# A change to a kernel

A Trainium2 kernel in Tile. Each change is traced through the code before it is run; then its result is given, and at the end why.

## The inputs

From the reference program:

~~~python
D_MODEL = 1024
BATCH = 1
SEQ = 512
DEPTH = 2
HEAD_DIM = 64
A_HEADS = 16
A_WIDTH = A_HEADS * HEAD_DIM
DILATED_PAIRS = ((128, 1), (512, 4), (2048, 16))
B_HEADS = D_MODEL // (2 * HEAD_DIM)
B_QK_WIDTH = 2 * B_HEADS * HEAD_DIM
B_V_DIM = 2 * HEAD_DIM
B_WIDTH = B_HEADS * B_V_DIM
IN_WIDTHS = (A_WIDTH, A_WIDTH, A_WIDTH, A_WIDTH,
             B_QK_WIDTH, B_QK_WIDTH, B_WIDTH, B_WIDTH,
             D_MODEL, D_MODEL)
IN_TOTAL = sum(IN_WIDTHS)
ROPE_THETA = 500000.0
ROPE_DIM = HEAD_DIM // 4
Q_BLOCK = 128
RMS_EPS = 1e-6
SUBLN_EPS = 1e-5
NEG = -1e30
kernel_name = 'hybrid_dilated_diff_gated_trunk'
_drawn_inputs = setup_inputs
def setup_inputs(seed: int = 0) -> dict:
    key = jax.random.key(seed)
    ks = jax.random.split(key, 16)
    f32 = jnp.float32
    x = jax.random.normal(ks[0], (BATCH, SEQ, D_MODEL), f32)
    norm_w = 1.0 + 0.02 * jax.random.normal(ks[1], (DEPTH, D_MODEL), f32)
    w_in = jax.random.normal(ks[2], (DEPTH, D_MODEL, IN_TOTAL), f32) * D_MODEL ** -0.5
    lambda_q1 = 0.1 * jax.random.normal(ks[3], (DEPTH, HEAD_DIM), f32)
    lambda_k1 = 0.1 * jax.random.normal(ks[4], (DEPTH, HEAD_DIM), f32)
    lambda_q2 = 0.1 * jax.random.normal(ks[5], (DEPTH, HEAD_DIM), f32)
    lambda_k2 = 0.1 * jax.random.normal(ks[6], (DEPTH, HEAD_DIM), f32)
    subln_w = 1.0 + 0.02 * jax.random.normal(ks[7], (DEPTH, B_V_DIM), f32)
    w_proj_a = jax.random.normal(ks[8], (DEPTH, A_WIDTH, D_MODEL), f32) * A_WIDTH ** -0.5
    w_proj_b = jax.random.normal(ks[9], (DEPTH, B_WIDTH, D_MODEL), f32) * B_WIDTH ** -0.5
    w_out = jax.random.normal(ks[10], (DEPTH, D_MODEL, D_MODEL), f32) * D_MODEL ** -0.5
    final_norm_w = 1.0 + 0.02 * jax.random.normal(ks[11], (D_MODEL,), f32)
    return {'x': x, 'norm_w': norm_w, 'w_in': w_in,
            'lambda_q1': lambda_q1, 'lambda_k1': lambda_k1,
            'lambda_q2': lambda_q2, 'lambda_k2': lambda_k2,
            'subln_w': subln_w, 'w_proj_a': w_proj_a, 'w_proj_b': w_proj_b,
            'w_out': w_out, 'final_norm_w': final_norm_w}
def setup_inputs(seed=0):
    import zlib
    import numpy as np
    out = dict(_drawn_inputs(seed))
    spreads = {}
    factors = {'norm_w': 3.663, 'subln_w': 8.0, 'final_norm_w': 2.828}
    for name, (base, spread) in spreads.items():
        noise = np.random.default_rng([zlib.crc32(name.encode()), seed]).standard_normal(out[name].shape)
        drawn = base * np.exp(spread * noise) if base else spread * noise
        out[name] = jnp.asarray(drawn.astype(out[name].dtype))
    for name, factor in factors.items():
        out[name] = (out[name] * factor).astype(out[name].dtype)
    return out
~~~

## The kernel

This version passes the check below. Parts that the changes do not touch are left out, as marked.

~~~python
import math
from contextlib import ExitStack
import numpy as np
import concourse.bass as bass
import concourse.tile as tile
from concourse import mybir
from concourse._compat import with_exitstack
F32 = mybir.dt.float32
F32R = mybir.dt.float32r
AF = mybir.ActivationFunctionType
OP = mybir.AluOpType
PSUM = bass.MemoryType.PSUM
DRAM = bass.MemoryType.DRAM
P = 128
T = 512
D = 1024
NB = 8
DEPTH = 2
HD = 64
SCALE = HD ** -0.5
BIG = 1e30
SWAP = [(i ^ 8) if i < 16 else i for i in range(32)]
def bits(ap):
    return ap.bitcast(F32)
@with_exitstack
def trunk_kernel(ctx: ExitStack, tc: tile.TileContext, x, xtok, ws, norm_w, subln_w, final_w, lams, negb, rope,
                 ident_in, out):
    nc = tc.nc
    fix = ctx.enter_context(tc.tile_pool(name="fix", bufs=1))
    blk = ctx.enter_context(tc.tile_pool(name="blk", bufs=32))
    wpool = ctx.enter_context(tc.tile_pool(name="wpool", bufs=3))
    att = ctx.enter_context(tc.tile_pool(name="att", bufs=2))
    tmp = ctx.enter_context(tc.tile_pool(name="tmp", bufs=10))
    small = ctx.enter_context(tc.tile_pool(name="small", bufs=4))
    psj = ctx.enter_context(tc.tile_pool(name="psj", bufs=3, space=PSUM))
    pss = ctx.enter_context(tc.tile_pool(name="pss", bufs=2, space=PSUM))
    pst = ctx.enter_context(tc.tile_pool(name="pst", bufs=2, space=PSUM))
    pso = ctx.enter_context(tc.tile_pool(name="pso", bufs=1, space=PSUM))
    dram = ctx.enter_context(tc.tile_pool(name="dram", bufs=1, space=DRAM))
    x1_dram = dram.tile([4, P, 2, T], F32, name="x1_dram")
    pa_dram = dram.tile([DEPTH, 4, P, D], F32, name="pa_dram")
    g_dram = dram.tile([DEPTH, 2, 4, P, D], F32, name="g_dram")
    v_dram = dram.tile([DEPTH, 2, 8, P, 4, P], F32, name="v_dram")
    yb_dram = dram.tile([DEPTH, 6, P, 2, T], F32, name="yb_dram")
    def b4(name):
        return blk.tile([P, 2, T], F32R, tag="b4", name=name)
    def f4(name):
        return blk.tile([P, 2, T], F32, tag="b4", name=name)
    def t2(name):
        return tmp.tile([P, T], F32, tag="t2", name=name)
    chunks, loads = plan()
    preps, need, first_prep, first_load = [], [], [], []
    n = 0
    for c, ch in enumerate(chunks):
        first_prep.append(len(preps))
        first_load.append(n)
        if ch[0] == "S":
            preps += [(c, i) for i in range(14)]
            need += [n + k for k in (3, 4, 4, 4, 5, 6, 6, 6)] + [n + 8] * 6
            n += 8
        else:
# ... lines 62 to 64 left out
            n += m
    raw, whi, wlo = {}, {}, {}
    n_load = [0]
    n_prep = [0]
    quarters = {}
    def load_to(i):
        while n_load[0] < min(i, len(loads)):
            j = n_load[0]
            if loads[j][0] == "add":
                n_load[0] += 1
                continue
            raw[j] = f4(f"raw{j}")
            to = raw[j].rearrange("p a t -> p (a t)")
            nc.sync.dma_start(to, ws[j])
            n_load[0] += 1
    def split(j, src):
        whi[j] = wpool.tile([P, 1024], F32R, tag="whi", name=f"whi{j}")
        wlo[j] = wpool.tile([P, 1024], F32R, tag="wlo", name=f"wlo{j}")
        nc.scalar.activation(whi[j], src, AF.Copy)
        nc.vector.tensor_tensor(wlo[j], src, bits(whi[j]), OP.subtract)
    def flat(t):
        return t.rearrange("p a t -> p (a t)")
    def sum_of(c, name, p, of, add):
        t = quarters[c, name, p] = f4(f"{name}_{c}{p}")
        nc.scalar.activation(flat(t), flat(of), AF.Copy, scale=-1.0)
        nc.gpsimd.dma_start(out=flat(t), in_=add, accum_op=OP.add)
    def stage_S(c, p):
        l0 = first_load[c]
        load_to(l0 + p + 1)
        quarters[c, "11", p] = raw.pop(l0 + p)
        sum_of(c, "T1", p, quarters[c, "11", p], ws[l0 + 6 + p])
    def prep_S(j, c, i):
        l0, q, p = first_load[c], quarters, i % 2
        if i < 2:
            q[c, "22", p] = raw.pop(l0 + 2 + p)
        elif i in (6, 7):
            q[c, "21", p] = raw.pop(l0 + 4 + p)
        name = ("11", "T1", "T2", "21", "T3", "22", "21")[i // 2]
        split(j, flat(q[c, name, p]))
        if i < 2:
            sum_of(c, "T3", p, q[c, "22", p], ws[l0 + 6 + p])
        elif i < 4:
            q[c, "T2", p] = f4(f"T2_{c}{p}")
            nc.vector.tensor_tensor(q[c, "T2", p], q[c, "T1", p], q[c, "22", p], OP.subtract)
        elif i in (8, 9):
            nc.vector.tensor_tensor(q[c, "21", p], q[c, "21", p], q[c, "T2", p], OP.add)
    def prep_to(i):
        while n_prep[0] <= min(i, len(preps) - 1):
            j = n_prep[0]
            c, k = preps[j]
# ... lines 115 to 117 left out
            else:
                split(j, flat(raw.pop(first_load[c] + k)))
            n_prep[0] += 1
            load_to(need[min(j + 3, len(need) - 1)])
            if j + 2 < len(preps):
                c, k = preps[j + 2]
                if chunks[c][0] == "S" and k < 2:
                    stage_S(c, k)
    chunk_no = [0]
    def next_chunk(what):
        c = chunk_no[0]
        chunk_no[0] += 1
        assert chunks[c][1] == what, (chunks[c], what)
        return c, first_prep[c]
    nw = fix.tile([P, DEPTH, NB], F32, name="nw")
    nc.sync.dma_start(nw, norm_w)
    ident = fix.tile([P, P], F32, name="ident")
    sw_in = fix.tile([P, DEPTH], F32, name="sw_in")
    nbt = fix.tile([P, 2, T], F32, name="nbt")
    ct = fix.tile([P, T], F32, name="ct")
    st = fix.tile([P, T], F32, name="st")
    rb = fix.tile([P, T], F32, name="rb")
    mhalf = fix.tile([P, 4], F32, name="mhalf")
    nc.vector.memset(mhalf, -0.5)
    pt0 = fix.tile([P, 2, 512], F32R, name="pt0")
    pt1 = fix.tile([P, 2, 640], F32R, name="pt1")
    pt2 = fix.tile([P, 2, 256], F32R, name="pt2")
    nc.gpsimd.memset(bits(pt1[:, :, 0:128]), 0.0)
    st_ = {"y": {}, "z": {}, "v": {}, "qk": {}}
    def h_block(layer, k, src):
        if k % 2 == 0 and (layer, k // 2) not in st_["hf"]:
            st_["hf"][layer, k // 2] = f4(f"hf{layer}{k // 2}")
        f = st_["hf"][layer, k // 2][:, k % 2]
        nc.scalar.activation(f, src, AF.Copy, scale=nw[:, layer, k:k + 1])
        h = b4(f"h{layer}_{k}")
        nc.vector.tensor_copy(h[:, 0], f)
        nc.vector.tensor_tensor(h[:, 1], f, bits(h[:, 0]), OP.subtract)
        st_["hnew"][k] = h
    LO, HI = slice(0, 256), slice(256, 512)
# ... lines 157 to 171 left out
    def h_split(layer, names):
        for name in names:
            for j in range(2):
                t = st_["sf"][name, j].rearrange("p k t -> p (k t)")
                s = b4(f"{name}_{layer}{j}")
                nc.scalar.activation(s[:, 0], t, AF.Copy)
                nc.vector.tensor_tensor(s[:, 1], t, bits(s[:, 0]), OP.subtract)
                st_["s"][name, j] = s
    def inv_sqrt(r, ps, scale, eps):
        nc.vector.tensor_scalar(r, ps[:, 0:4], scale, eps, OP.mult, OP.add)
        nc.gpsimd.tensor_tensor(r, r, mhalf, OP.pow)
    def square(layer, tb, c, src):
        if "ss" not in st_:
            st_["ss"] = small.tile([P, 2, 4], F32, tag="ssum", name=f"ss{layer}", bufs=2)
        ss = st_["ss"]
        scr = tmp.tile([P, T], F32, tag="t2", name=f"scr{layer}{tb}{c}")
        nc.scalar.activation(scr, src, AF.Square, accum_out=ss[:, c, tb:tb + 1])
    def rstd_cols():
        ss = st_.pop("ss")
        r = small.tile([P, 4], F32, tag="rstd", name="rstd", bufs=2)
        nc.vector.tensor_tensor(r, ss[:, 0], ss[:, 1], OP.add)
        inv_sqrt(r, r, 1.0 / D, 1e-6)
        st_["rcol"] = r
    def layer_tables():
        ps = pst.tile([P, T], F32, tag="t", name="ps_rb")
        for tb in range(4):
            nc.tensor.transpose(ps[:, tb * P:(tb + 1) * P], st_["rcol"][:, tb:tb + 1].to_broadcast([P, P]), ident)
        nc.scalar.activation(rb, ps, AF.Copy)
        nc.gpsimd.tensor_tensor(ct, rb, ct, OP.mult)
        nc.gpsimd.tensor_tensor(st, rb, st, OP.mult)
    def proj_T(what, rhs, evac, pool=None, tag="pj"):
        steps = []
        c, j0 = next_chunk(what)
        hold = {}
        def step(b, k):
            if b == 0 and k == 0:
                prep_to(j0 + 2)
            if k == 0:
                hold[b] = (pool or psj).tile([P, T], F32, tag=tag, name=f"pj{c}_{b}")
# ... lines 211 to 222 left out
        return steps
    def tok3(ps, hh, hl, wi, o, n, first, last):
        w_h, w_l = whi[wi][:, o:o + n], wlo[wi][:, o:o + n]
        nc.tensor.matmul(ps, hh, w_h, start=first, stop=False, skip_group_check=True)
        nc.tensor.matmul(ps, hh, w_l, start=False, stop=False, skip_group_check=True)
        nc.tensor.matmul(ps, hl, w_h, start=False, stop=last, skip_group_check=True)
    def proj_V(what, lhs, evac):
        steps = []
        c, j0 = next_chunk(what)
        hold = {}
        def step(tb, k):
            if tb == 0 and k == 0:
                prep_to(j0 + 2)
            if k == 0:
                hold[tb] = psj.tile([P, T], F32, tag="pj", name=f"pv{c}_{tb}")
            hb, t = lhs(k), slice(tb * P, tb * P + P)
            tok3(hold[tb][:, :256], hb[:, 0, t], hb[:, 1, t], j0 + k // 4, 256 * (k % 4), 256, k == 0, k == 7)
            if tb == 3 and k == 3:
                prep_to(j0 + 3)
            if k == 7:
                evac(tb, hold.pop(tb))
        for tb in range(4):
            for k in range(8):
                steps.append((360, lambda tb=tb, k=k: step(tb, k)))
        return steps
    ring = [0]
    def bank(name):
        ring[0] += 1
        pool, tag = (psj, "pj") if ring[0] % 5 < 3 else (pss, "s")
        return pool.tile([P, T], F32, tag=tag, name=name)
    def proj_W(what, lhs, evac):
        steps = []
        c, j0 = next_chunk(what)
        hold = {}
        def step(k, tb):
            if tb == 0 and k % 2 == 0:
                prep_to(j0 + k // 2 + 2)
            if k == 0:
                hold[tb] = bank(f"pw{c}_{tb}")
            hb, t = lhs(k), slice(tb * P, tb * P + P)
            tok3(hold[tb], hb[:, 0, t], hb[:, 1, t], j0 + k // 2, 512 * (k % 2), 512, k == 0, k == 7)
            if k == 7:
                evac(tb, hold.pop(tb))
# ... lines 266 to 269 left out
    def proj_S(what, evac, hook=None):
        steps = []
        c, j0 = next_chunk(what)
        X, Y, Z, cp = {}, {}, {}, {}
        def operand(i, kk, a):
            if i in (0, 3, 6):
                hb = st_["h"][kk + (0, 4)[i > 0]]
                o = 128 * a + (256 if i == 6 else 0)
            else:
                hb = st_["s"][{1: "S1", 2: "S2", 4: "S3", 5: "S4"}[i], kk // 2]
                o = 256 * (kk % 2) + 128 * a
            return hb[:, 0, o:o + P], hb[:, 1, o:o + P]
        def keep(name, ps, a):
            cp[name, a] = t2(f"{name}_{c}{a}")
            nc.scalar.activation(cp[name, a], ps, AF.Copy)
        def add(name, ps, a):
            t = cp.pop((name, a))
            nc.vector.tensor_tensor(t, ps, t, OP.add)
            return t
        def done(i, a):
            if i == 0:
                keep("c1", X[a], a)
            elif i == 1:
                keep("c5", Y[a], a)
            elif i == 2:
                keep("c2", X[a], a)
            elif i == 3:
                evac(a, 0, add("c1", Z.pop(a), a))
            elif i == 4:
                evac(2 + a, 1, add("c5", X[a], a))
            elif i == 5:
                evac(a, 1, add("c2", Y.pop(a), a))
            else:
                evac(2 + a, 0, X.pop(a))
        def step(i, kk, a):
            if a == 0 and kk % 2 == 0:
                prep_to(j0 + 2 * i + kk // 2 + 2)
            if kk == 0:
                if i == 0:
                    X[a] = pss.tile([P, T], F32, tag="s", name=f"X{c}_{a}")
                elif i == 1:
                    Y[a] = psj.tile([P, T], F32, tag="pj", name=f"Y{c}_{a}")
                elif i == 3:
                    Z[a] = pst.tile([P, T], F32, tag="t", name=f"Z{c}_{a}")
                if hook:
                    hook(i, a)
            ps = (X, Y, X, Z, X, Y, X)[i][a]
            hh, hl = operand(i, kk, a)
            tok3(ps, hh, hl, j0 + 2 * i + kk // 2, 512 * (kk % 2), 512, kk == 0 and i in (0, 1, 3),
                 kk == 3 and i in (3, 5, 6))
            if kk == 3:
                done(i, a)
        for i in range(7):
            for kk in range(4):
                for a in range(2):
                    steps.append((683, lambda i=i, kk=kk, a=a: step(i, kk, a)))
        return steps
    def hrhs(k):
        return st_["h"][k]
    def move(to, of):
        nc.sync.dma_start(bits(to), bits(of))
    def ev_qk(key):
        def f(b, ps):
            sw = t2(f"sw{key}{b}")
            nc.vector.stream_shuffle(sw, ps, SWAP)
            r = t2(f"rot{key}{b}")
            nc.vector.tensor_tensor(r, ps, ct, OP.mult)
            nc.gpsimd.tensor_tensor(sw, sw, st, OP.mult)
            nc.vector.tensor_tensor(r, r, sw, OP.add)
            hl = b4(f"hl{key}{b}")
            f_ = -SCALE if b == 0 else 1.0
            nc.scalar.activation(hl[:, 1], r, AF.Copy, scale=f_)
            nc.vector.scalar_tensor_tensor(hl[:, 0], r, f_, bits(hl[:, 1]), OP.mult, OP.subtract)
            if b == 0:
                qx = b4(f"qx{key}")
                for half in range(2):
                    mine = slice(64 * half, 64 * half + 64)
                    move(qx[0:64, half], hl[mine, 1])
                    move(qx[64:128, half], hl[mine, 0])
                st_["qk"][key] = [qx]
            else:
                for half in range(2):
                    kx = b4(f"kx{key}{half}")
                    mine = slice(64 * half, 64 * half + 64)
                    move(kx[0:64], hl[mine])
                    move(kx[64:128, 0], hl[mine, 1])
                    move(kx[64:128, 1], hl[mine, 0])
                    st_["qk"][key].append(kx)
        return f
    def ev_v(layer, br):
        def f(tb, half, src):
            v = t2(f"v{layer}{br}{tb}{half}") if (tb >= 2 and half == 0) else src
            nc.scalar.activation(v, src, AF.Copy, scale=st_["rcol"][:, tb:tb + 1])
            to = v_dram[layer, br, 4 * half:4 * half + 4, :, tb].rearrange("u p c -> p u c")
            nc.sync.dma_start(to, v.rearrange("p (u c) -> p u c", u=4))
        return f
    def load_v(key, store):
        store["vf"] = t2(f"vf{key}").rearrange("p (t c) -> p t c", t=4)
        nc.sync.dma_start(store["vf"], v_dram[key[0], key[1], key[2]])
    def split_v(key, store):
        n = 2 if key[1] == 0 else 1
        f = store["vf"].rearrange("p t (h d) -> p t h d", h=n)
        v = b4(f"vt{key}")
        vv = flat(v).rearrange("p (t h s d) -> p t h s d", t=4, h=n, s=2)
        nc.scalar.activation(vv[:, :, :, 0], f, AF.Copy)
        nc.vector.tensor_tensor(vv[:, :, :, 1], f, bits(vv[:, :, :, 0]), OP.subtract)
        store["v"] = flat(v).rearrange("p (t c) -> p t c", t=4)
    def ev_gate(layer, which):
        def f(tb, half, src):
            g = t2(f"g{layer}{which}{tb}{half}") if (tb >= 2 and half == 0) else src
            nc.scalar.activation(g, src, AF.Sigmoid, scale=st_["rcol"][:, tb:tb + 1])
            nc.sync.dma_start(g_dram[layer, which, tb, :, T * half:T * half + T], g)
        return f
    def ev_z(key):
        def f(b, ps):
            if b == 0:
                st_["z"][key] = att.tile([P, 2, T], F32, tag="z", name=f"z{key}")
            z = st_["z"][key]
            nc.vector.tensor_tensor(z[:, b], ps, rb, OP.mult)
            if b == 1:
                nc.scalar.activation(z, z, AF.Silu)
        return f
    def s_steps(key, half, br, store):
        qx, kx = st_["qk"][key][0], st_["qk"][key][1 + half]
        mn = small.tile([P, 4], F32, tag="mn", name=f"mn{key}{half}")
        den = small.tile([P, 4], F32, tag="den", name=f"den{key}{half}")
        pr = store["p", half] = []
        store["den", half] = den
        def s(i):
            n = (i + 1) * P
            ps = pss.tile([P, T], F32, tag="s", name=f"s{key}{half}{i}")
            q = qx[:, half, i * P:(i + 1) * P]
            if i == 1:
                p = att.tile([P, n], F32, tag="p1", bufs=3, name=f"p{key}{half}1")
            else:
                if i == 0:
                    store["pt", half] = f4(f"p{key}{half}").rearrange("p a t -> p (a t)")
                c = (896, 0, 512, 0)[i]
                p = store["pt", half][:, c:c + n]
            bias = nbt[:, br, 384 - 128 * i:512]
            if i == 0:
                nc.tensor.matmul(ps[:, :2 * P], q, kx[:, :, :P], start=True, stop=True)
                nc.vector.tensor_tensor(p, ps[:, :P], bias, OP.add)
                bias = p
                ps = ps[:, P:]
            else:
                nc.tensor.matmul(ps[:, :n], q, kx[:, 0, :n], start=True, stop=False)
                nc.tensor.matmul(ps[:, :n], q, kx[:, 1, :n], start=False, stop=True)
            nc.vector.tensor_tensor_reduce(p, ps[:, :n], bias, 1.0, 3e38, OP.add, OP.min, mn[:, i:i + 1])
            nc.scalar.activation(p, p, AF.Exp, bias=mn[:, i:i + 1], scale=-1.0, accum_out=den[:, i:i + 1])
            pr.append(p)
        return [(520, lambda i=i: s(i)) for i in range(4)]
    def t_steps(key, pr):
        def t(which):
            ps = pst.tile([P, T], F32, tag="t", name=f"t{key}{which}")
            if which == 0:
                todo = [(0, i, i * P) for i in range(4)]
                n, dst = 512, pt0[:, :, 0:512]
            elif which == 1:
                todo = [(3, 3, 0)] + [(1, i, i * P) for i in range(1, 4)]
                n, dst = 512, pt1[:, :, 128:640]
            else:
                todo = [(2, 2, 0), (2, 3, P)]
                n, dst = 256, pt2[:, :, 0:256]
            for j, i, c in todo:
                nc.tensor.transpose(ps[:, c:c + P], pr[i][:, j * P:(j + 1) * P], ident)
            nc.scalar.activation(dst[:, 0], ps[:, :n], AF.Copy)
            nc.vector.tensor_tensor(dst[:, 1], ps[:, :n], bits(dst[:, 0]), OP.subtract)
        return [(440, lambda w=w: t(w)) for w in range(3)]
    def pt_rhs(j, s):
        return [pt0[:, s, 0:512], pt1[:, s, 256:640], pt2[:, s, 0:256], pt1[:, s, 0:256]][j]
    def pt_block(j, i, s):
        t, c = ((pt0, i * P), (pt1, 256 + (i - 1) * P), (pt2, (i - 2) * P), (pt1, P))[j]
        return t[:, s, c:c + P]
    COL = [0, 128, 256, 256]
    def a_pair(layer, u):
        key = (layer, 0, u)
        store = {}
        def norm(half):
            r = small.tile([P, 4], F32, tag="r", name=f"r{key}{half}")
            nc.vector.reciprocal(r, store["den", half])
            for i in range(4):
                p = store["p", half][i]
                nc.scalar.activation(p, p, AF.Copy, scale=r[:, i:i + 1])
        def pv(half):
            o = pso.tile([P, T], F32, tag="o", name=f"o{key}{half}")
            for n, j in enumerate((0, 1, 3, 2)):
                v = store["v"][:, j, P * half:P * half + P]
                for s in range(2):
                    nc.tensor.matmul(o[:, COL[j]:], v, pt_rhs(j, s), start=(n == 0 and s == 0), stop=(n == 3 and s == 1))
            if half == 0:
                store["y"] = t2(f"y{key}")
                mine, other = slice(0, 64), slice(64, 128)
            else:
                mine, other = slice(64, 128), slice(0, 64)
            c = t2(f"c{key}{half}")
            nc.scalar.activation(c[mine], o[other], AF.Copy)
            nc.vector.tensor_tensor(store["y"][mine], o[mine], c[mine], OP.add)
        def fin():
            y = b4(f"ya{key}")
            st_["y"][layer, 0, u] = y
            f = store["y"]
            nc.vector.tensor_tensor(f, f, st_["z"][layer, 0, u // 2][:, u % 2], OP.mult)
            nc.scalar.activation(y[:, 0], f, AF.Copy)
            nc.vector.tensor_tensor(y[:, 1], f, bits(y[:, 0]), OP.subtract)
        def scores(half):
            ss = s_steps(key, half, 0, store)
            if half == 0:
                load_v(key, store)
            else:
                ss = [(0, lambda: split_v(key, store))] + ss
            w, f = ss[-1]
            ss[-1] = (w, lambda: (f(), norm(half)))
            return ss
        def values(half):
            vv = t_steps((key, half), store["p", half]) + [(1200, lambda: pv(half))]
            return vv + [(0, fin)] if half else vv
        return scores, values
    def b_head(layer, u):
        key = (layer, 1, u)
        store = {}
        def comb():
            r = small.tile([P, 4], F32, tag="rb0", name=f"rb{key}")
            q = small.tile([P, 4], F32, tag="rb1", name=f"rq{key}")
            nc.vector.reciprocal(q, store["den", 1])
            nc.vector.reciprocal(r, store["den", 0])
            nc.vector.scalar_tensor_tensor(q, q, nlam[:, layer:layer + 1], store["den", 0], OP.mult, OP.mult)
            store["r"] = r
            for i in range(4):
                p, p2 = store["p", 0][i], store["p", 1][i]
                nc.vector.scalar_tensor_tensor(p, p2, q[:, i:i + 1], p, OP.mult, OP.add)
        def pv(half):
            ps = pso.tile([P, T], F32, tag="o", name=f"o{key}{half}")
            for n in range(2):
                i = 2 * half + n
                for j in range(i + 1):
                    v = store["v"][:, j]
                    for s in range(2):
                        nc.tensor.matmul(ps[:, 256 * n:256 * n + 256], pt_block(j, i, s), v,
                                         start=(j == 0 and s == 0), stop=(j == i and s == 1))
            if half == 0:
                store["o"] = tmp.tile([P, 4, P], F32, tag="t2", name=f"of{key}")
                store["ss"] = small.tile([P, 4], F32, tag="rs", name=f"rs{key}")
            o = store["o"][:, 2 * half:2 * half + 2]
            pp = ps.rearrange("p (n s d) -> p n s d", n=2, s=2)
            nc.scalar.activation(o, pp[:, :, 0], AF.Copy)
            nc.vector.tensor_tensor(o, pp[:, :, 1], o, OP.add)
            for n in range(2):
                i = 2 * half + n
                r = store["r"][:, i:i + 1]
                scr = small.tile([P, P], F32, tag="sqs", name=f"sqs{key}{i}", bufs=2)
                nc.scalar.activation(scr, o[:, n], AF.Square, scale=r, accum_out=store["ss"][:, i:i + 1])
        def rms():
            r = store["ss"]
            inv_sqrt(r, r, 1.0 / P, 1e-5)
        def scale():
            r = store["ss"]
            nc.vector.tensor_tensor(r, r, store["r"], OP.mult)
            o = store["o"]
            nc.vector.tensor_tensor(o, o, r.unsqueeze(2).to_broadcast([P, 4, P]), OP.mult)
        def turn():
            ps = pst.tile([P, T], F32, tag="t", name=f"ot{key}")
            for tb in range(4):
                nc.tensor.transpose(ps[:, tb * P:(tb + 1) * P], store["o"][:, tb], ident)
            f = t2(f"yf{key}")
            z = st_["z"][layer, 1, u // 2][:, u % 2]
            nc.vector.scalar_tensor_tensor(f, ps, subw[:, layer:layer + 1], z, OP.mult, OP.mult)
            y = b4(f"yb{key}")
            st_["y"][layer, 1, u] = y
            nc.scalar.activation(y[:, 0], f, AF.Copy)
            nc.vector.tensor_tensor(y[:, 1], f, bits(y[:, 0]), OP.subtract)
            if u < 6:
                nc.sync.dma_start(yb_dram[layer, u], bits(y))
        def scores(half):
            ss = s_steps(key, half, 1, store)
            if half == 0:
                load_v(key, store)
            else:
                ss = [(0, lambda: split_v(key, store))] + ss
                w, f = ss[-1]
                ss[-1] = (w, lambda: (f(), comb()))
            return ss
        def values(half):
            if half == 0:
                return t_steps((key, 0), store["p", 0]) + [(900, lambda: pv(0)), (900, lambda: pv(1))]
            return [(0, rms), (0, scale), (0, lambda: None), (430, turn)]
        return scores, values
    def back(layer):
        for u in range(6):
            y = st_["y"][layer, 1, u] = b4(f"yr{layer}{u}")
            nc.sync.dma_start(bits(y), yb_dram[layer, u])
    def run(main, side=()):
        tot_m = sum(w for w, _ in main) or 1
        done, j = 0.0, 0
        n = len(side)
        for w, f in main:
            f()
            done += w
            while j < n and (j + 1) / (n + 1) <= done / tot_m:
                side[j][1]()
                j += 1
        while j < n:
            side[j][1]()
            j += 1
    def qk(layer, br, u):
        return lambda: proj_T((layer, "qk", br, u), hrhs, ev_qk((layer, br, u)))
    def zz(layer, br, s):
        return lambda: proj_T((layer, "z", br, s), hrhs, ev_z((layer, br, s)))
    def vs(layer, br):
        return lambda: proj_S((layer, "v", br), ev_v(layer, br))
    def gate(layer, which):
        return lambda: proj_S((layer, "gate", which), ev_gate(layer, which))
    pres = {}
    def pa(layer, i):
        c = slice(256 * i, 256 * i + 256)
        def pre():
            st_["pg", i] = f4(f"pg{layer}{i}").rearrange("p a (b c) -> p (a b) c", b=2)
            nc.sync.dma_start(st_["pg", i], g_dram[layer, 0, :, :, c].rearrange("t p c -> p t c"))
        def ev(tb, ps):
            t = st_["pg", i]
            nc.vector.tensor_tensor(t[:, tb], ps[:, :256], t[:, tb], OP.mult)
            if tb == 3:
                nc.sync.dma_start(pa_dram[layer, :, :, c].rearrange("t p c -> p t c"), t)
        pres[i] = pre
        return lambda: proj_V((layer, "pa", i), lambda k: st_["y"][layer, 0, k], ev)
    def turned(name, of):
        ps = pst.tile([P, T], F32, tag="t", name=name)
        for tb in range(4):
            nc.tensor.transpose(ps[:, tb * P:(tb + 1) * P], of(tb), ident)
        return ps
    def pb(layer, i):
        c = slice(T * i, T * i + T)
        m = {}
        def pre():
            for tb in range(4):
                m[tb] = f4(f"m{layer}{i}{tb}")
                nc.sync.dma_start(m[tb][:, 0], g_dram[layer, 1, tb, :, c])
                nc.sync.dma_start(m[tb][:, 1], pa_dram[layer, tb, :, c])
        def ev(tb, ps):
            g = m[tb]
            nc.vector.tensor_tensor(g[:, 0], ps, g[:, 0], OP.mult)
            nc.vector.tensor_tensor(g[:, 0], g[:, 0], g[:, 1], OP.add)
        def turn(j):
            k = 4 * i + j
            ps = turned(f"mt{layer}{k}", lambda tb: m[tb][:, 0, j * P:(j + 1) * P])
            mm = b4(f"mg{layer}{k}")
            st_["mg", k] = mm
            nc.scalar.activation(mm[:, 0], ps, AF.Copy)
            nc.vector.tensor_tensor(mm[:, 1], ps, bits(mm[:, 0]), OP.subtract)
        def turns():
            return [(300, lambda j=j: turn(j)) for j in range(4)]
        main = lambda: [(0, pre)] + proj_W((layer, "pb", i), lambda k: st_["y"][layer, 1, k], ev)
        return main, turns
    def outp(layer, i):
        c = slice(T * i, T * i + T)
        r = {}
        def pre():
            for tb in range(4):
                r[tb] = t2(f"xr{layer}{i}{tb}")
                nc.sync.dma_start(r[tb], xtok[tb, :, i])
        def ev(tb, ps):
            nc.vector.tensor_tensor(r[tb], ps, r[tb], OP.add)
            nc.sync.dma_start(x1_dram[tb, :, i], r[tb])
            square(layer + 1, tb, i, r[tb])
        def turn(j):
            h_block(layer + 1, 4 * i + j, turned(f"xt{layer}{i}{j}", lambda tb: r[tb][:, j * P:(j + 1) * P]))
        def turns():
            return [(300, lambda j=j: turn(j)) for j in range(4)]
        main = lambda: [(0, pre)] + proj_W((layer, "out", i), lambda k: st_["mg", k], ev)
        return main, turns
    xo = {}
    def final_out(layer, i):
        def pre():
            for tb in range(4):
                if i == 0:
                    xo[tb] = f4(f"xo{tb}")
                nc.sync.dma_start(xo[tb][:, i], x1_dram[tb, :, i])
        def ev(tb, ps):
            r = xo[tb][:, i]
            nc.vector.tensor_tensor(r, ps, r, OP.add)
            square(DEPTH, tb, i, r)
            if i == 1:
                ss = st_["ss"]
                rs = small.tile([P, 2], F32, tag="rf", name=f"rf{tb}")
                nc.vector.tensor_tensor(rs[:, 0:1], ss[:, 0, tb:tb + 1], ss[:, 1, tb:tb + 1], OP.add)
                nc.vector.tensor_scalar(rs[:, 0:1], rs[:, 0:1], 1.0 / D, 1e-6, OP.mult, OP.add)
                nc.gpsimd.tensor_tensor(rs[:, 1:2], rs[:, 0:1], mhalf[:, 0:1], OP.pow)
            nc.vector.tensor_tensor(r, r, fwb[:, i], OP.mult)
            if i == 1:
                nc.scalar.activation(xo[tb][:, 0], xo[tb][:, 0], AF.Copy, scale=rs[:, 1:2])
                nc.sync.dma_start(out[tb, :, 0], xo[tb][:, 0])
                nc.vector.tensor_scalar(xo[tb][:, 1], xo[tb][:, 1], rs[:, 1:2], None, OP.mult)
                nc.sync.dma_start(out[tb, :, 1], xo[tb][:, 1])
        return lambda: [(0, pre)] + proj_W((layer, "out", i), lambda k: st_["mg", k], ev)
    def chain(*parts):
        s = []
        for p in parts:
            s += p()
        return s
    st_["hnew"], st_["hf"], st_["sf"], st_["s"] = {}, {}, {}, {}
    for i in range(4):
        xt = f4(f"x0_{i}")
        st_["hf"][0, i] = xt
        if i == 0:
            for k in range(2):
                nc.sync.dma_start(xt[:, k], x[k])
                load_to(k + 1)
        else:
            nc.sync.dma_start(xt, x[2 * i:2 * i + 2].rearrange("m p t -> p m t"))
    xts = []
    for tb in range(4):
# ... lines 681 to 688 left out
    for tb in range(4):
# ... lines 690 to 694 left out
    nc.sync.dma_start(nbt, negb)
    nc.sync.dma_start(sw_in, subln_w)
    nlam = fix.tile([P, DEPTH], F32, name="nlam")
    subw = fix.tile([P, DEPTH], F32, name="subw")
    def lambdas():
        lam_t = t2("lam_t")
        nc.sync.dma_start(lam_t, bass.AP(tensor=lams.tensor, offset=lams.offset, ap=[[0, P], [1, DEPTH * 4 * HD]]))
        lam_in = lam_t.rearrange("p (l i d) -> p l i d", l=DEPTH, i=4)
        e = small.tile([P, DEPTH, 2], F32, tag="lam", name="lam_e", bufs=1)
        scr = small.tile([P, HD], F32, tag="lams", name="lam_s", bufs=1)
        for layer in range(DEPTH):
# ... lines 706 to 709 left out
        for layer in range(DEPTH):
            init = 0.8 - 0.6 * math.exp(-0.3 * layer)
            nc.vector.tensor_tensor(nlam[:, layer:layer + 1], e[:, layer, 1:2], e[:, layer, 0:1], OP.subtract)
            nc.vector.tensor_scalar(nlam[:, layer:layer + 1], nlam[:, layer:layer + 1], -init, None, OP.add)
            nc.vector.tensor_scalar(subw[:, layer:layer + 1], sw_in[:, layer:layer + 1], 1.0 - init, None, OP.mult)
    for layer in range(DEPTH):
        st_["h"] = dict(st_["hnew"])
        st_["hnew"] = {}
        heads = [a_pair(layer, u) for u in range(8)] + [b_head(layer, u) for u in range(8)]
        late = []
        t = []
        for i, pool, tag in ((0, pss, "s"), (1, psj, "pj")):
            t += proj_T((layer, "z", 0, i), hrhs, lambda b, ps, e=ev_z((layer, 0, i)): late.append((e, b, ps)), pool, tag)
        def tables():
            rstd_cols()
            layer_tables()
            for e, b, ps in late:
                e(b, ps)
            late.clear()
        run(t[:25] + [(0, lambda: h_sums(layer, ("S1", "S2"))), (0, lambda: h_split(layer, ("S1", "S2"))), (0, tables)] + t[25:])
        for e, b, ps in late:
            e(b, ps)
        if layer == 0:
            lambdas()
        g = gate(layer, 0)()
        run(g[:4] + [(0, lambda: h_sums(layer, ("S3", "S4")))] + g[4:12] + [(0, lambda: h_split(layer, ("S3", "S4")))] + g[12:])
        run(vs(layer, 0)())
        run(gate(layer, 1)())
        run(qk(layer, 0, 0)())
        run(vs(layer, 1)())
        todo = {"qk": qk, "z": zz, "pa": pa}
        for w, names in enumerate(WINDOWS):
            side = []
            for half in range(2):
                here = heads[w][0](half)
                side += mix(here, heads[w - 1][1](half)) if w else here
            main = chain(*[todo[n[0]](layer, *n[1:]) for n in names])
            main = [(0, pres[n[1]]) for n in names if n[0] == "pa"] + main
            run(main + [(0, lambda: back(layer))] if w == 15 else main, side)
        last = layer + 1 == DEPTH
        b = [pb(layer, i) for i in range(2)]
        rest = heads[15][1](0) + heads[15][1](1) + [(0, lambda: None)] * 2
        if last:
            fwb = f4("fwb")
            nc.sync.dma_start(fwb, bass.AP(tensor=final_w.tensor, offset=final_w.offset, ap=[[0, P], [1, D]]))
            run(b[0][0](), rest)
            run(b[1][0](), b[0][1]())
            run(final_out(layer, 0)(), b[1][1]())
            run(final_out(layer, 1)())
        else:
            o = [outp(layer, i) for i in range(2)]
            run(b[0][0](), rest)
            run(b[1][0](), b[0][1]())
            run(b[1][1]())
            run(o[0][0]())
            nc.sync.dma_start(ct, rope[0])
            nc.sync.dma_start(st, rope[1])
            run(o[1][0](), o[0][1]())
            run(o[1][1]())
def mix(a, b):
    n, m = len(a), len(b)
    steps = [((i + 0.5) / n, 0, a[i]) for i in range(n)] + [((i + 0.6) / m, 1, b[i]) for i in range(m)]
    return [s[2] for s in sorted(steps, key=lambda s: s[:2])]
def windows():
    w = [[] for _ in range(16)]
    for u in range(1, 16):
        w[u - 1].append(("qk", u // 8, u % 8))
    for s, at in ((2, 3), (3, 5), (4, 7), (5, 11), (6, 13), (7, 15)):
        w[at].insert(0, ("z", s // 4, s % 4))
    for i, at in enumerate((9, 10, 12, 14)):
        w[at].append(("pa", i))
    return w
WINDOWS = windows()
def plan():
    chunks, loads = [], []
    r = np.arange
    for layer in range(DEPTH):
        order = [("z", 0, 0), ("z", 0, 1), ("gate", 0), ("v", 0), ("gate", 1), ("qk", 0, 0), ("v", 1)] + [n for w in WINDOWS for n in w]
        order += [(n, i) for n in ("pb", "out") for i in range(2)]
        for n in order:
            kind = {"gate": "S", "v": "S", "qk": "T", "z": "T", "pa": "V", "pb": "W", "out": "W"}[n[0]]
            chunks.append((kind, (layer, *n)))
            mat = n[0] if n[0] in ("pa", "pb", "out") else "in"
            if kind == "S":
                c = 8192 + 1024 * n[1] if n[0] == "gate" else 2048 + 4096 * n[1]
                f = [r(c, c + 512), r(c + 512, c + 1024)]
                for kh, p, fh in ((0, 0, 0), (0, 1, 0), (1, 0, 1), (1, 1, 1), (1, 0, 0), (1, 1, 0), (0, 0, 1), (0, 1, 1)):
                    loads.append((kind if kh >= fh else "add", mat, layer, 512 * kh + 256 * p, 256, f[fh]))
            elif kind == "W":
                for p in range(4):
                    loads.append((kind, mat, layer, 256 * p, 256, r(512 * n[1], 512 * n[1] + 512)))
            else:
                if n[0] == "qk":
                    q = 4096 * n[1] + 128 * n[2]
                    c = np.concatenate([r(q, q + 128), r(q + 1024, q + 1152)])
# ... lines 805 to 807 left out
                for p in range(2):
                    loads.append((kind, mat, layer, 512 * p, 512, c))
    return chunks, loads
def stream(mats):
    loads = plan()[1]
    o = np.empty((len(loads), P, 1024), np.float32)
    for i, (_, mat, layer, r0, n, c) in enumerate(loads):
        w = mats[mat][layer, r0:r0 + n, c[0]:c[0] + len(c)] if c[-1] - c[0] == len(c) - 1 else mats[mat][layer, r0:r0 + n][:, c]
        o[i].reshape(P, n // P, len(c))[:] = w.reshape(n // P, P, len(c)).transpose(1, 0, 2)
    return o
def tables():
    f = np.float32
    a = np.arange(0, 16, 2, dtype=f) / f(16)
    inv = f(1.0) / np.power(500000.0, a.astype(np.float64)).astype(f)
    ang = np.arange(T, dtype=f)[:, None] * inv[None, :].astype(f)
    c, s = np.cos(ang.astype(np.float64)).astype(f), np.sin(ang.astype(np.float64)).astype(f)
    rope = np.zeros((2, P, T), f)
    rope[0] = 1.0
    for h in (0, 64):
        for half in range(2):
# ... lines 828 to 838 left out
def kernel(x, norm_w, w_in, lambda_q1, lambda_k1, lambda_q2, lambda_k2, subln_w, w_proj_a, w_proj_b, w_out,
# ... lines 840 to 856 left out
    args = [nc.dram_tensor(f"{n}_d", a.shape, mybir.dt.from_np(a.dtype), kind="ExternalInput").ap()
            for n, a in arrays.items()]
    o = nc.dram_tensor("out_d", (4, P, 2, T), F32, kind="ExternalOutput").ap()
# ... lines 860 to 865 left out
~~~

## The check

Each version is built for the chip and then run in the instruction-level simulator with its race detector on. The run must end, and the outputs must be finite and agree with the reference within bounds. A version can fail by a data race, a semaphore race, a deadlock, NaN or inf, wrong values, a read of memory that it has not written, or a refusal by the build. The simulator fills memory that was never written with NaN and refuses most reads of bytes that still belong to an earlier tile. Tile gives a tile its slot at its first write; tiles of one tag take their slots in the order in which the code first writes them, while other ready work may be reordered; a deadlock over slots is found when the kernel is built. The race detector takes semaphore waits and drains, with what follows from them, as order. Queue order serves between TensorE's matmuls and transposes, except in the row-tile case below; on another engine it does not order a compute instruction's write after an earlier compute instruction's read, whatever the distance. It also counts as data races, when nothing orders them, two engines on one PSUM bank and 32-partition quadrant, reads included; two matmuls from different row tiles of one tiling mode into one bank and quadrant; and two Pool instructions in which different Q7 cores both read or both write the same 16 partitions, the cores being counted from each operand's start partition. A wait on an engine's compute instruction covers its earlier compute instructions. Most reads of SBUF or PSUM bytes last written under another tensor's name are refused, padding included.

## Change 1, to the kernel above

~~~diff
--- before.py
+++ after.py
@@ -19,6 +19,7 @@
 HD = 64
 SCALE = HD ** -0.5
 BIG = 1e30
+LAG = 6000
 SWAP = [(i ^ 8) if i < 16 else i for i in range(32)]
 def bits(ap):
     return ap.bitcast(F32)
@@ -26,8 +27,9 @@
 def trunk_kernel(ctx: ExitStack, tc: tile.TileContext, x, xtok, ws, norm_w, subln_w, final_w, lams, negb, rope,
                  ident_in, out):
     nc = tc.nc
+    ctx.enter_context(tc.manual_schedule(engines={mybir.EngineType.PE}))
     fix = ctx.enter_context(tc.tile_pool(name="fix", bufs=1))
-    blk = ctx.enter_context(tc.tile_pool(name="blk", bufs=32))
+    blk = ctx.enter_context(tc.tile_pool(name="blk", bufs=29))
     wpool = ctx.enter_context(tc.tile_pool(name="wpool", bufs=3))
     att = ctx.enter_context(tc.tile_pool(name="att", bufs=2))
     tmp = ctx.enter_context(tc.tile_pool(name="tmp", bufs=10))
@@ -73,8 +75,11 @@
             if loads[j][0] == "add":
                 n_load[0] += 1
                 continue
-            raw[j] = f4(f"raw{j}")
-            to = raw[j].rearrange("p a t -> p (a t)")
+            if loads[j][0] == "S":
+                t = f4(f"raw{j}")
+            else:
+                t = wpool.tile([P, 2, T], F32, tag="raw", name=f"raw{j}")
+            raw[j], to = t, flat(t)
             nc.sync.dma_start(to, ws[j])
             n_load[0] += 1
     def split(j, src):
@@ -327,7 +332,7 @@
     def hrhs(k):
         return st_["h"][k]
     def move(to, of):
-        nc.sync.dma_start(bits(to), bits(of))
+        nc.gpsimd.dma_start(bits(to), bits(of))
     def ev_qk(key):
         def f(b, ps):
             sw = t2(f"sw{key}{b}")
@@ -361,7 +366,7 @@
             v = t2(f"v{layer}{br}{tb}{half}") if (tb >= 2 and half == 0) else src
             nc.scalar.activation(v, src, AF.Copy, scale=st_["rcol"][:, tb:tb + 1])
             to = v_dram[layer, br, 4 * half:4 * half + 4, :, tb].rearrange("u p c -> p u c")
-            nc.sync.dma_start(to, v.rearrange("p (u c) -> p u c", u=4))
+            nc.scalar.dma_start(to, v.rearrange("p (u c) -> p u c", u=4))
         return f
     def load_v(key, store):
         store["vf"] = t2(f"vf{key}").rearrange("p (t c) -> p t c", t=4)
@@ -378,7 +383,7 @@
         def f(tb, half, src):
             g = t2(f"g{layer}{which}{tb}{half}") if (tb >= 2 and half == 0) else src
             nc.scalar.activation(g, src, AF.Sigmoid, scale=st_["rcol"][:, tb:tb + 1])
-            nc.sync.dma_start(g_dram[layer, which, tb, :, T * half:T * half + T], g)
+            nc.scalar.dma_start(g_dram[layer, which, tb, :, T * half:T * half + T], g)
         return f
     def ev_z(key):
         def f(b, ps):
@@ -390,12 +395,13 @@
                 nc.scalar.activation(z, z, AF.Silu)
         return f
     def s_steps(key, half, br, store):
-        qx, kx = st_["qk"][key][0], st_["qk"][key][1 + half]
-        mn = small.tile([P, 4], F32, tag="mn", name=f"mn{key}{half}")
-        den = small.tile([P, 4], F32, tag="den", name=f"den{key}{half}")
-        pr = store["p", half] = []
-        store["den", half] = den
         def s(i):
+            if i == 0:
+                store["mn", half] = small.tile([P, 4], F32, tag="mn", name=f"mn{key}{half}")
+                store["den", half] = small.tile([P, 4], F32, tag="den", name=f"den{key}{half}")
+                store["p", half] = []
+            qx, kx = st_["qk"][key][0], st_["qk"][key][1 + half]
+            mn, den, pr = store["mn", half], store["den", half], store["p", half]
             n = (i + 1) * P
             ps = pss.tile([P, T], F32, tag="s", name=f"s{key}{half}{i}")
             q = qx[:, half, i * P:(i + 1) * P]
@@ -419,8 +425,9 @@
             nc.scalar.activation(p, p, AF.Exp, bias=mn[:, i:i + 1], scale=-1.0, accum_out=den[:, i:i + 1])
             pr.append(p)
         return [(520, lambda i=i: s(i)) for i in range(4)]
-    def t_steps(key, pr):
+    def t_steps(key, store, half):
         def t(which):
+            pr = store["p", half]
             ps = pst.tile([P, T], F32, tag="t", name=f"t{key}{which}")
             if which == 0:
                 todo = [(0, i, i * P) for i in range(4)]
@@ -475,14 +482,14 @@
         def scores(half):
             ss = s_steps(key, half, 0, store)
             if half == 0:
-                load_v(key, store)
+                ss = [(0, lambda: load_v(key, store))] + ss
             else:
                 ss = [(0, lambda: split_v(key, store))] + ss
             w, f = ss[-1]
             ss[-1] = (w, lambda: (f(), norm(half)))
             return ss
         def values(half):
-            vv = t_steps((key, half), store["p", half]) + [(1200, lambda: pv(half))]
+            vv = t_steps((key, half), store, half) + [(1200, lambda: pv(half))]
             return vv + [(0, fin)] if half else vv
         return scores, values
     def b_head(layer, u):
@@ -539,11 +546,11 @@
             nc.scalar.activation(y[:, 0], f, AF.Copy)
             nc.vector.tensor_tensor(y[:, 1], f, bits(y[:, 0]), OP.subtract)
             if u < 6:
-                nc.sync.dma_start(yb_dram[layer, u], bits(y))
+                nc.gpsimd.dma_start(yb_dram[layer, u], bits(y))
         def scores(half):
             ss = s_steps(key, half, 1, store)
             if half == 0:
-                load_v(key, store)
+                ss = [(0, lambda: load_v(key, store))] + ss
             else:
                 ss = [(0, lambda: split_v(key, store))] + ss
                 w, f = ss[-1]
@@ -551,13 +558,23 @@
             return ss
         def values(half):
             if half == 0:
-                return t_steps((key, 0), store["p", 0]) + [(900, lambda: pv(0)), (900, lambda: pv(1))]
+                return t_steps((key, 0), store, 0) + [(900, lambda: pv(0)), (900, lambda: pv(1))]
             return [(0, rms), (0, scale), (0, lambda: None), (430, turn)]
         return scores, values
     def back(layer):
         for u in range(6):
             y = st_["y"][layer, 1, u] = b4(f"yr{layer}{u}")
             nc.sync.dma_start(bits(y), yb_dram[layer, u])
+    def merge(main, side):
+        done, j = 0.0, 0
+        for w, f in main:
+            f()
+            done += w
+            while j < len(side) and side[j][0] <= done:
+                side[j][1]()
+                j += 1
+        for _, f in side[j:]:
+            f()
     def run(main, side=()):
         tot_m = sum(w for w, _ in main) or 1
         done, j = 0.0, 0
@@ -579,18 +596,19 @@
         return lambda: proj_S((layer, "v", br), ev_v(layer, br))
     def gate(layer, which):
         return lambda: proj_S((layer, "gate", which), ev_gate(layer, which))
-    pres = {}
+    def pres_of(layer, i):
+        def pre():
+            c = slice(256 * i, 256 * i + 256)
+            st_["pg", i] = f4(f"pg{layer}{i}").rearrange("p a (b c) -> p (a b) c", b=2)
+            nc.sync.dma_start(st_["pg", i], g_dram[layer, 0, :, :, c].rearrange("t p c -> p t c"))
+        return pre
     def pa(layer, i):
         c = slice(256 * i, 256 * i + 256)
-        def pre():
-            st_["pg", i] = f4(f"pg{layer}{i}").rearrange("p a (b c) -> p (a b) c", b=2)
-            nc.sync.dma_start(st_["pg", i], g_dram[layer, 0, :, :, c].rearrange("t p c -> p t c"))
         def ev(tb, ps):
             t = st_["pg", i]
             nc.vector.tensor_tensor(t[:, tb], ps[:, :256], t[:, tb], OP.mult)
             if tb == 3:
-                nc.sync.dma_start(pa_dram[layer, :, :, c].rearrange("t p c -> p t c"), t)
-        pres[i] = pre
+                nc.gpsimd.dma_start(pa_dram[layer, :, :, c].rearrange("t p c -> p t c"), t)
         return lambda: proj_V((layer, "pa", i), lambda k: st_["y"][layer, 0, k], ev)
     def turned(name, of):
         ps = pst.tile([P, T], F32, tag="t", name=name)
@@ -629,7 +647,7 @@
                 nc.sync.dma_start(r[tb], xtok[tb, :, i])
         def ev(tb, ps):
             nc.vector.tensor_tensor(r[tb], ps, r[tb], OP.add)
-            nc.sync.dma_start(x1_dram[tb, :, i], r[tb])
+            nc.gpsimd.dma_start(x1_dram[tb, :, i], r[tb])
             square(layer + 1, tb, i, r[tb])
         def turn(j):
             h_block(layer + 1, 4 * i + j, turned(f"xt{layer}{i}{j}", lambda tb: r[tb][:, j * P:(j + 1) * P]))
@@ -738,27 +756,34 @@
         run(qk(layer, 0, 0)())
         run(vs(layer, 1)())
         todo = {"qk": qk, "z": zz, "pa": pa}
-        for w, names in enumerate(WINDOWS):
-            side = []
-            for half in range(2):
-                here = heads[w][0](half)
-                side += mix(here, heads[w - 1][1](half)) if w else here
-            main = chain(*[todo[n[0]](layer, *n[1:]) for n in names])
-            main = [(0, pres[n[1]]) for n in names if n[0] == "pa"] + main
-            run(main + [(0, lambda: back(layer))] if w == 15 else main, side)
+        main, side = [], []
+        for w in range(17):
+            names = WINDOWS[w] if w < 16 else []
+            here = [heads[w][0](half) if w < 16 else [] for half in range(2)]
+            there = [heads[w - 1][1](half) if w else [] for half in range(2)]
+            steps = mix(here[0], there[0]) + mix(here[1], there[1])
+            new = [(0, pres_of(layer, n[1])) for n in names if n[0] == "pa"]
+            new += chain(*[todo[n[0]](layer, *n[1:]) for n in names])
+            if w == 15:
+                new.append((0, lambda: back(layer)))
+            if w == 16:
+                b = [pb(layer, i) for i in range(2)]
+                new = b[0][0]()
+            first, length = sum(m[0] for m in main), sum(m[0] for m in new)
+            end = first + length * (0.7 if w == 16 else 1) + LAG * (w < 15)
+            first += LAG * (w < 16)
+            side += [(first + (end - first) * (j + 1) / (len(steps) + 1), f) for j, (_, f) in enumerate(steps)]
+            main += new
+        merge(main, side)
         last = layer + 1 == DEPTH
-        b = [pb(layer, i) for i in range(2)]
-        rest = heads[15][1](0) + heads[15][1](1) + [(0, lambda: None)] * 2
         if last:
             fwb = f4("fwb")
             nc.sync.dma_start(fwb, bass.AP(tensor=final_w.tensor, offset=final_w.offset, ap=[[0, P], [1, D]]))
-            run(b[0][0](), rest)
             run(b[1][0](), b[0][1]())
             run(final_out(layer, 0)(), b[1][1]())
             run(final_out(layer, 1)())
         else:
             o = [outp(layer, i) for i in range(2)]
-            run(b[0][0](), rest)
             run(b[1][0](), b[0][1]())
             run(b[1][1]())
             run(o[0][0]())
@@ -775,7 +800,7 @@
     for u in range(1, 16):
         w[u - 1].append(("qk", u // 8, u % 8))
     for s, at in ((2, 3), (3, 5), (4, 7), (5, 11), (6, 13), (7, 15)):
-        w[at].insert(0, ("z", s // 4, s % 4))
+        w[at].append(("z", s // 4, s % 4))
     for i, at in enumerate((9, 10, 12, 14)):
         w[at].append(("pa", i))
     return w
~~~

### Trace

1. The hunks in order.
- `LAG = 6000` is a constant; `tc.manual_schedule(engines={PE})` fixes TensorE to code order; `blk` goes from 32 to 29 slots of 4096 bytes per partition.
- `load_to`: weight loads other than kind "S" go to `wpool` tag "raw", three slots of 4096 bytes.
- `move` goes to the Pool queue; stores of V and gates go to the ACT queue.
- `s_steps`, `t_steps`: tiles `mn`, `den`, the list `p` and the lookup of `qk` move inside the steps.
- `load_v` becomes a zero-weight step in both head kinds; the `yb_dram`, `pa_dram` and `x1_dram` stores go to the Pool queue.
- `merge` is new; `pres_of` replaces `pres`.
- The window loop becomes one list with lagged side work and a 17th window that holds `pb` 0; the old `rest` goes.
- `windows()` appends z after qk.

2. Space. `blk` loses 3 x 4096 = 12288 bytes per partition; "raw" adds 3 x 2 x 512 x 4 = 12288. The SBUF total is unchanged. PSUM pools are 3 + 2 + 2 + 1 = 8 banks as before.

3. Queues. SP, ACT and Pool may each issue DMAs. `move` copies F32 bits to F32 bits, so there is no cast, and no transfer transposes. The DRAM targets are tiles of the `dram` pool, so `load_v`, `back`, `pb.pre` and `final_out` get a dependency on the stores. The Trainium skill's DMA page says two DMAs on one queue are not ordered by that queue; here the order comes from Tile's waits on tile accesses, not the queue.

4. Does building all steps first read anything too early? `proj_*` call `next_chunk` eagerly. The new loop calls them in `WINDOWS` order, then `pb` 0 at w = 16, then `pb` 1 and "out". `plan()` uses the same `WINDOWS` and then pb 0, pb 1, out 0, out 1, so the assert holds even with z moved. `qx, kx = ...` now sits in `s(i)`, and `pr = store["p", half]` in `t`, so neither is evaluated while the list is built. `pres_of(layer, n[1])` binds its index. `back` binds `layer`, and the merge runs within the same layer.

5. Times. The step weights of proj_T are left out; `tok3` with 512 columns is weighted 683 in proj_S, and `t[:25]` of two chunks agrees with 16 steps each, so a T chunk is taken as about 10928. V is 32 x 360 = 11520. Window w starts at F_w. Its side work runs from F_w + 6000 to F_(w+1) + 6000 for w up to 14; w = 15 runs from F_15 + 6000 to F_16; w = 16 covers the first 0.7 of `pb` 0. These spans abut, so the list is monotone. `mix` with an empty list divides nothing.

6. qk before scores: head w's `kx` is emitted by F_w (head 0 before the loop), and its scores begin at F_w + 6000. `load_v` precedes `split_v`, as they lie in halves 0 and 1.

7. Does `pa` 0 find all eight `ya`? Head 7's `fin` is the last step of window 8's side, at about F_9 + 5450. Window 9 is `[qk, pa]`, so `pa` starts at F_9 + 10928. Under the weight of step 5, `st_["y"][layer, 0, 7]` exists by then.

8. Does z exist before `turn`? Head 10 needs z(1, 1), appended in window 11 (length 21856). `turn` is step 19 with divisor 20: F_11 + 6000 + 20763 = F_11 + 26763, after z ends at 21856. Window 13 repeats this.
The tight case is window 15: `[z(1,3)]`, end F_15 + 10928. Head 14's `turn` is due at F_15 + 6000 + 0.95 x 4928, about F_15 + 10682. The 15th z step ends at 10245 and the 16th at 10928, so `turn` runs after the 16th `f()`, which emits Silu. It comes in one step behind.

9. z slots: `att` tag "z" has two. z(0, 2) takes z(0, 0)'s; head 1's `fin` is done by F_3 + 6000 and z(0, 2) is first written at about F_3 + 16392. z(0, 3) needs z(0, 1) free: head 3's `fin` by F_5 + 6000, again before the write. The append is what makes this hold. Tag "p1" (3): `s1` is at 0.5 of half 0 and `t(1)` of the previous head at 0.4 (0.32 for a b head), so no fourth tile is live.

10. `back`: head 13's `turn` is emitted by F_15 + 6000; `back` stands after z at F_15 + 10928. The names `st_["y"][layer, 1, 0..5]` are then rebound after their stores. Head 15's `turn` comes by 0.7 of `pb` 0, while proj_W takes k outermost and reads k = 7 at 7/8. The banks of `pb` 0 come from `psj` and `pss`; all scores have been emitted by F_16, and values use `pst` and `pso`.

11. Can 29 slots deadlock? Count live tiles in code order.
S preps: before j = 0, 11 x 2, T1 x 2, 22 x 2 = 6. Prep 1 ends with 22 x 2, T3 x 2, T1 x 2 and 21 p0 = 7. Prep 2 ends at 8. Prep 3 allocates T2 p1 at 9, then drops T1 p1. In `vs(layer, 1)`: h 8 + s 8 + head 0's qx, kx, kx 3 + 9 = 28, within 29.
Gate 0: h 8, S1 and S2 4, hf 4, preps 8, then S3 and S4 4 = 28 if the sums live in hf; lines of h_sums are left out, so this count is not complete.

12. Windows 9 to 14: h 8, ya 8, pg 1. When `kx` of head w+1 is written: qk of two heads 6, one `hl`, `pt` 2, one v, one transient `yb` at most: 28. In the tail of window 8, with qk 8 and 9 (6), `pt` 2, v 1, and qx and hl (s3 is due at F_9 + 4907, so it is emitted just after qx at F_9 + 5464), the sum is lower. In the last windows h and ya go before yr 6 and m 4 arrive. None exceeds 29.

13. "raw" with three slots: prep j splits raw j, then `load_to(need[j + 3])`. If each T prep needs one load, raws j+1 to j+3 are live: three. Were it four, the load would wait for `split` j+1, which writes only "whi" and "wlo" and does not depend on that load.

14. TensorE in code order: could a matmul wait on a later one? `prep_to(j0 + 2)` writes whi j0 + 2 over j0 - 1, whose matmuls came earlier. In proj_V, `prep_to(j0 + 3)` follows `tok3` at tb = 3, k = 3, the last reader of j0. `late` holds two `pss` tiles and the `psj` ones; `layer_tables` uses `pst`. No backward wait is found.

15. `den` and `mn` have a new creation point but the same writers (`tensor_tensor_reduce`, Exp with `accum_out`) before `norm` and `comb`. Each PSUM tile still has its own bank, and Tile places its waits per bank.

16. Weighing. No certain fault was found. The riskiest new access is head 14's read of z(1, 3) in window 15, closed by `side[j][0] <= done` being met only after the sixteenth z step. The next risk is the 29 slots, where counts reach 28 and h_sums is not shown; a deadlock at the build would be the way to fail. A pass is forecast.

Verdict before the run: it passes the check (chance of passing: 80 in 100).

### Result

The version passed the check. It also gave the right result on a Trainium2 chip.

## Why change 1 passed

A near version deadlocked:

~~~text
DeadlockException: Deadlock detected!
Tile raw94_6052 (needed by I-6053, InstDMACopy from kernel.py::83) is waiting for a slot of tag 'raw' of pool 'wpool' (bufs=3); all of that tag's slots are held by raw91_5754, raw92_5845, raw93_5940.
Tile whi115_6048 (needed by I-6050, InstActivation from kernel.py::88) is waiting for a slot of tag 'whi' of pool 'wpool' (bufs=3); all of that tag's slots are held by whi112_5750, whi113_5841, whi114_5936.
Tile s(0, 1, 7)10_5986 (needed by I-5988, InstMatmult from kernel.py::417) is waiting for a slot of tag 's' of pool 'pss' (bufs=2); all of that tag's slots are held by pw32_2_5974, pw32_3_5980.
[cut]
~~~

From that version to this one:

~~~diff
--- before.py
+++ after.py
@@ -770,6 +770,8 @@
                 b = [pb(layer, i) for i in range(2)]
                 new = b[0][0]()
-            start, length = sum(m[0] for m in main), sum(m[0] for m in new) * (0.7 if w == 16 else 1)
-            side += [(start + LAG * (w < 16 or 0.5) + length * (j + 1) / (len(steps) + 1), f) for j, (_, f) in enumerate(steps)]
+            first, length = sum(m[0] for m in main), sum(m[0] for m in new)
+            end = first + length * (0.7 if w == 16 else 1) + LAG * (w < 15)
+            first += LAG * (w < 16)
+            side += [(first + (end - first) * (j + 1) / (len(steps) + 1), f) for j, (_, f) in enumerate(steps)]
             main += new
         merge(main, side)
~~~

It holds because every score is issued before the first `proj_W` bank is taken. `proj_W` holds its four banks from k = 0 until `evac` at k = 7, and `bank` puts `pw32_2` and `pw32_3` in pool `pss`, tag "s", which has two slots. Scores also take "s". With `manual_schedule` on PE, a score matmul issued inside that span stands ahead of the later `proj_W` matmuls that would free those slots.

`end = first + length * (0.7 if w == 16 else 1) + LAG * (w < 15)` gives window 15 no lag at its end, so head 15's scores all fall due before F_16.

The near version used `start + LAG * (w < 16 or 0.5) + length * (j + 1) / (len(steps) + 1)`. With T steps at 683, as the trace takes them, score 0 of half 1 is step 13 of 19, due at F_15 + 6000 + 7103, that is 2175 into `pb` 0. If `proj_W` steps also weigh 683 (that line is not printed), this falls after the fourth, once all four banks are taken. The message agrees: `s(0, 1, 7)10` waits on `pw32_2` and `pw32_3`. The waits of `raw94` and `whi115` are likely consequences. The slot rule comes from the code and the message.

The trace in hindsight. The forecast was right. Step 10 decided it: "all scores have been emitted by F_16", which rests on step 5's "w = 15 runs from F_15 + 6000 to F_16". The trace ranked head 14's read of z(1, 3) as riskier; that read closes too (due at 10682, z ends at 10928), but the near run broke on the "s" slots. One count in step 12 is low. In the tail of window 8, head 8's `s0` of half 1 (due at F_9 + 1629) comes before head 7's last transposes, and its `split_v` before head 7's last `pv`, so `pt` reaches 3 and v 2. With h 8, ya 7, pg 1 and qk 6 that is 27, so the step's conclusion stands. The T-chunk weights in steps 5, 7, 8, 9, 10 and 12 rest on a left-out line of `proj_T`. Step 11 rests on `h_sums`, and step 13 on left-out lines of `plan` and the prep tables. The pass settles the doubts over 29 `blk` slots and three "raw" slots for this build.

To carry over. When one engine is fixed to code order and work is delayed by a lag, check at the last window that no delayed step needs a slot whose holders are freed only by later instructions of that same engine.
